# A change to a kernel

A Trainium2 kernel in raw Bass. Each change is traced through the code before it is run; then its result is given, and at the end why.

## The inputs

From the reference program:

~~~python
D_MODEL = 1024
BATCH = 1
SEQ = 512
DEPTH = 1
BRANCH_WIDTH = D_MODEL
N_BRANCH = 3
EPS = 1e-6
NEG_INF = -1e30
FORCED = 1e4
LRU_WIDTH = BRANCH_WIDTH
LRU_BLOCKS = 8
LRU_BLOCK = LRU_WIDTH // LRU_BLOCKS
CONV_WIDTH = 4
LRU_C = 8.0
NSA_HEADS = 16
NSA_KV_HEADS = 4
NSA_GROUP = NSA_HEADS // NSA_KV_HEADS
NSA_HEAD_DIM = BRANCH_WIDTH // NSA_HEADS
NSA_WIDTH = NSA_HEADS * NSA_HEAD_DIM
CMP_BLOCK = 32
CMP_STRIDE = 16
CMP_HIDDEN = 256
SLC_BLOCK = 64
SLC_TOP_N = 8
SLC_Q_BLOCK = 64
WINDOW = 256
Q_BLOCK = 128
GLA_HEADS = 4
GLA_KEY_WIDTH = D_MODEL // 2
GLA_VALUE_WIDTH = BRANCH_WIDTH
GLA_DK = GLA_KEY_WIDTH // GLA_HEADS
GLA_DV = GLA_VALUE_WIDTH // GLA_HEADS
GLA_GATE_RANK = 16
GLA_TAU = 16.0
GLA_CHUNK = 32
REL_BUCKETS = 32
REL_MAX_EXACT = 16
REL_MAX_DIST = 128
D_FF = -(-8 * D_MODEL // (3 * 256)) * 256
IN_WIDTH = sum(IN_SIZES)
DEPTH_2 = 2
N_MIXERS = 2
SSD_D_INNER = 2 * D_MODEL
SSD_HEAD_DIM = 64
SSD_N_HEADS = SSD_D_INNER // SSD_HEAD_DIM
SSD_N_GROUPS = 4
def setup_inputs(seed=0):
    out = dict(first_inputs(seed))
    for name, value in second_inputs(seed + 1).items():
        if name != "x":
            out[name + "_2"] = value
    return out
def setup_inputs(seed=0):
    import zlib
    import numpy as np
    out = dict(_drawn_inputs(seed))
    spreads = {}
    factors = {'lru_b_gates': 8.0,
     'ssd_conv_b_2': 8.0,
     'ssd_d_2': 8.0,
     'ssd_norm_w_2': 8.0,
     'moe_b_router_group_2': 8.0,
     'moe_b_router_expert_2': 7.078}
    for name, (base, spread) in spreads.items():
        noise = np.random.default_rng([zlib.crc32(name.encode()), seed]).standard_normal(out[name].shape)
        drawn = base * np.exp(spread * noise) if base else spread * noise
        out[name] = jnp.asarray(drawn.astype(out[name].dtype))
    for name, factor in factors.items():
        out[name] = (out[name] * factor).astype(out[name].dtype)
    return out
~~~

## The kernel

This version passes the check below. Parts that the changes do not touch are left out, as marked.

~~~python
from contextlib import ExitStack, contextmanager
import numpy as np
import concourse.bass as bass
from concourse import mybir
from concourse.bass import ds
F32 = mybir.dt.float32
F32R = mybir.dt.float32r
I32 = mybir.dt.int32
U32 = mybir.dt.uint32
ALU = mybir.AluOpType
ACT = mybir.ActivationFunctionType
AX = mybir.AxisListType.X
P = 128
S = 512
TT = S // P
D = 1024
KD = D // P
EPS = 1e-6
NEG = -1e30
C_LRU_X, C_LRU_G, C_Q, C_KV = 0, 1024, 2048, 3072
C_GATE = C_KV + 1536
C_GLA_Q = C_GATE + 48
C_GLA_K = C_GLA_Q + 512
C_GLA_V = C_GLA_K + 512
# ... lines 25 to 29 left out
CW = 256
class Settle:
    def __init__(self, eng, sem, base=0):
        self.eng, self.sem, self.base, self.n = eng, sem, base, 0
# ... lines 34 to 39 left out
def stage(nc, *names):
    sems = [nc.alloc_semaphore(f"{n}_{nc.next_id()}") for n in names]
    with nc.Block() as block:
        yield block, sems
    for sem in RESTING:
        nc.release_semaphore(sem)
    for sem in sems:
        nc.gpsimd.sem_clear(sem)
    RESTING[:] = sems
def constants(nc, K, A):
    K.ident = nc.alloc_sbuf_tensor("ident", [P, P], F32)
    K.vec = nc.alloc_sbuf_tensor("vec", [P, 2, P], F32)
    rows = nc.alloc_sbuf_tensor("vec_rows", [P, 2, P], F32)
# ... lines 53 to 56 left out
    K.col = {}
# ... lines 58 to 88 left out
def vcol(K, name, i=0, n=1):
    half, at = K.col[name]
    return K.vec[:, half, at + i:at + i + n]
def rms_scale(nc, K, src, dst, width=D):
# ... lines 93 to 113 left out
def to_channels(nc, K, src, dst, n, scale=None, residues=False):
# ... lines 115 to 140 left out
class Pair:
    def __init__(self, mem, nc, name, shape):
        self.hi, self.lo = (mem.enter_context(nc.sbuf_tensor(f"{name}_{part}", shape, F32R)) for part in ("hi", "lo"))
TERMS = (("hi", "hi"), ("hi", "lo"), ("lo", "hi"))
def product(nc, out, a, b, kt, first=0, total=None):
    total = kt if total is None else total
    for k in range(first, first + kt):
        for n, (pa, pb) in enumerate(TERMS):
            last = nc.tensor.matmul(out, a(pa, k), b(pb, k), start=(k == 0 and n == 0), stop=(k == total - 1 and n == len(TERMS) - 1))
    return last
def narrow_product(nc, out, w, x):
    for k in range(KD):
        for n, part in enumerate((x.hi, x.lo)):
            last = nc.tensor.matmul(out, w[:, k, :], part[:, k, :].bitcast(F32), start=(k == 0 and n == 0), stop=(k == KD - 1 and n == 1))
    return last
def part_of(pair, part):
    return pair.hi if part == "hi" else pair.lo
def split(nc, pair, src, n, name):
    with stage(nc, "rounded", "split") as (block, (rounded, is_split)):
        @block.scalar
        def _(act):
            for k in range(n):
                nc.scalar.activation(pair.hi[:, k, :], src[:, k, :], ACT.Copy).then_inc(rounded, 1)
        @block.vector
        def _(dve):
            for k in range(n):
                dve.wait_ge(rounded, k + 1)
                nc.vector.tensor_tensor(pair.lo[:, k, :], src[:, k, :], pair.hi[:, k, :].bitcast(F32), ALU.subtract).then_inc(is_split, 1)
def split_weights(nc, dve, raw, hi, lo, rounded, count):
# ... lines 170 to 224 stand in the diff
        raw = mem.enter_context(nc.sbuf_tensor(f"raw_{nc.next_id()}", [P, SLOTS, D], F32))
        cut = Pair(mem, nc, f"cut_{nc.next_id()}", [P, SLOTS, D])
        with stage(nc, *[f"w_loaded{s}" for s in range(SLOTS)], "w_rounded", "w_split", "products", "done", "kept") as (block, sems):
            w_loaded, (w_rounded, w_split, products, done, kept) = sems[:SLOTS], sems[SLOTS:]
            @block.sync
            def _(sp):
                for k in range(kt):
                    if k >= SLOTS:
                        sp.wait_ge(w_split, k - SLOTS + 1)
                    sp.dma_start(raw[:, k % SLOTS, :], w[k * P:(k + 1) * P, :]).then_inc(w_loaded[k % SLOTS], 16)
            @block.vector
            def _(dve):
                for k in range(kt):
                    s = k % SLOTS
                    dve.wait_ge(w_loaded[s], 16 * (k // SLOTS + 1))
                    if k >= SLOTS:
                        dve.wait_ge(products, k - SLOTS + 1)
                    split_weights(nc, dve, raw[:, s, :], cut.hi[:, s, :], cut.lo[:, s, :], w_rounded, k + 1).then_inc(w_split, 1)
            @block.tensor
            def _(pe):
                for k in range(kt):
                    pe.wait_ge(w_split, k + 1)
                    for t in range(TT):
                        for half in range(2):
                            last = product(nc, K.bank[2 * t + half][:, :], lambda part, k: part_of(x, part)[:, k, t * P:(t + 1) * P],
                                           lambda part, k: part_of(cut, part)[:, k % SLOTS, half * 512:(half + 1) * 512], 1, k, kt)
                            if k == kt - 1 and half == 0:
                                last.then_inc(done, 1)
                        if k == kt - 1:
                            last.then_inc(done, 1)
                    if k < kt - 1:
                        last.then_inc(products, 1)
            @block.scalar
            def _(act):
                for b in range(8):
                    act.wait_ge(done, b + 1)
                    nc.scalar.activation(o[:, b // 2, (b % 2) * 512:(b % 2 + 1) * 512], K.bank[b][:, :], ACT.Copy).then_inc(kept, 1)
def lru(nc, K, A, y):
    with ExitStack() as mem:
        sb = lambda n, s: mem.enter_context(nc.sbuf_tensor(n, s, F32))
# ... lines 265 to 274 stand in the diff
        with stage(nc, "wg_loaded", "convolved", "products", "gated", "exped", "vec_step", "act_step", "rated", "halved", "rooted") as (
                block, (wg_loaded, convolved, products, gated, exped, vec_step, act_step, rated, halved, rooted)):
            @block.sync
            def _(sp):
                sp.dma_start(wg[:, :, :], A.lru_w_gates[0].rearrange("k n c e -> c (k n) e")).then_inc(wg_loaded, 16)
# ... lines 280 to 288 left out
            def _(act):
# ... lines 290 to 293 left out
                nc.scalar.activation(sp8[:, 1, :], vcol(K, "lam", 0, KD), ACT.Relu, scale=-1.0).then_inc(exped, 1)
# ... lines 295 to 347 left out
GW = 640
N_CMP = 31
HD = 64
def rel_bias(nc, K, A):
    K.bias_rows = nc.dram_tensor("bias_rows", (16, GW), F32, kind="Internal").ap()
    oh_dram = nc.inline_tensor(rel_bias_constants(), name="bucket_onehot").ap()
    with ExitStack() as mem:
        sb = lambda n, s: mem.enter_context(nc.sbuf_tensor(n, s, F32))
        oh, table, rows = sb("bucket_oh", [33, GW]), sb("rel_table33", [33, 16]), sb("bias_sb", [16, GW])
        with stage(nc, "loaded", "set", "products", "copied", "stored") as (block, (loaded, is_set, products, copied, stored)):
# ... lines 358 to 361 left out
            def _(sp):
# ... lines 363 to 366 left out
                sp.dma_start(K.bias_rows, rows[:, :]).then_inc(stored, 16)
                sp.wait_ge(stored, 16)
            @block.tensor
            def _(pe):
                pe.wait_ge(loaded, 32)
                for b, (lo, hi) in enumerate(((0, S), (S, GW))):
                    nc.tensor.matmul(K.bank[b][0:16, 0:hi - lo], table[:, :], oh[:, lo:hi], start=True, stop=True).then_inc(products, 1)
            @block.scalar
            def _(act):
# ... lines 376 to 450 stand in the diff
    with ExitStack() as mem:
        sb = lambda n, s: mem.enter_context(nc.sbuf_tensor(n, s, F32))
        qT = sb("nsa_q", [P, 8, S])
        kT = sb("nsa_k", [P, 4, S])
        v = sb("nsa_v", [P, TT, 2 * CW])
        gate = sb("nsa_gate", [P, TT, 48])
        kcT = sb("nsa_kc", [P, 2, N_CMP])
# ... lines 458 to 471 stand in the diff
def backwards(ap):
    (step, n), axes = ap.ap[-1], list(ap.ap[:-1])
    return bass.AP(ap.tensor, ap.offset + step * (n - 1), [*axes, [-step, n]])
def nsa_queries(nc, K, w, qT, gate):
    with ExitStack() as mem:
        wg = mem.enter_context(nc.sbuf_tensor("gate_w", [P, KD, 48], F32))
        raw = mem.enter_context(nc.sbuf_tensor("q_w", [P, KD, 512], F32))
        cut = Pair(mem, nc, "q_cut", [P, KD, 512])
        gateT = mem.enter_context(nc.sbuf_tensor("gateT", [48, S], F32))
        half = KD // 2
        with stage(nc, "g_loaded", "q_loaded", "q_rounded", "q_split", "products", "bank_free") as (
                block, (g_loaded, q_loaded, q_rounded, q_split, products, bank_free)):
            @block.sync
            def _(sp):
                sp.dma_start(wg[:, :, :], w[:, :, C_GATE:C_GATE + 48]).then_inc(g_loaded, 16)
                for gp in range(2):
                    if gp:
                        sp.wait_ge(q_split, 1)
                    for k in range(KD):
                        for a in range(2):
                            first = C_Q + gp * 512 + a * CW
# ... lines 493 to 525 left out
def nsa_attend(nc, K, gp, qT, kT, v, gate, kcT, vc, y):
    UNITS = [(a, i) for a in range(2) for i in range(TT)]
    U = len(UNITS)
    with ExitStack() as mem:
        sb = lambda n, s: mem.enter_context(nc.sbuf_tensor(f"at{gp}_{n}", s, F32))
# ... lines 531 to 541 left out
        with stage(nc, "loaded", "masked", "prepared", "staged", "scored", "biased", "exped", "weighted", "turned", "copied",
# ... lines 543 to 545 left out
            def shape(i):
# ... lines 547 to 549 left out
            def _(sp):
                src = bass.AP(K.bias_rows.tensor, gp * 8 * GW, [[1, P], [GW, 8], [1, S]])
# ... lines 552 to 669 left out
            def _(act):
                act.sem_inc(kept, 1)
                with act.Fori(0, 4) as it:
                    nc.scalar.activation(backwards(q[:, :].rearrange("p (t n) -> p t n", t=TT)),
                                         qT[:, ds(it + gp * 4, 1), :].rearrange("p o (t n) -> p (o t) n", t=TT), ACT.Copy).then_inc(staged, 1)
                    for step in range(U + 2):
# ... lines 676 to 687 left out
                        if step >= 2:
# ... lines 689 to 697 left out
                            nc.scalar.activation(pt[0:ncmp, S + 3 * P:2 * S], K.bank[5][0:ncmp, 3 * P:S], ACT.Copy).then_inc(copied, 1)
                    act.wait_ge(valued, it * U + U)
                    nc.scalar.activation(y[:, ds(it + gp * 4, 1), :].rearrange("p o (t n) -> p (o t) n", t=TT),
                                         backwards(K.bank[6][:, :].rearrange("p (t n) -> p t n", t=TT)), ACT.Copy).then_inc(kept, 1)
GH, GC = 4, 32
# ... lines 703 to 708 left out
def gla(nc, K, A, y):
    w = A.w_in[0].rearrange("(k p) m -> p k m", p=P)
    mask_dram = nc.inline_tensor(chunk_mask(), name="gla_chunk_mask").ap()
    with ExitStack() as mem:
        sb = lambda n, s: mem.enter_context(nc.sbuf_tensor(f"gla_{n}", s, F32))
        qt, kt = sb("qt", [P, GH, S]), sb("kt", [P, GH, S])
        ke = sb("ke", [P, GH, S])
# ... lines 716 to 723 stand in the diff
        state = sb("state", [P, 2, GH, DV])
        o = sb("o", [P, TT, D])
        ss = sb("ss", [P, 2, TT, GH])
        junk = sb("junk", [P, DV])
        with stage(nc, "loaded", "zeroed", "attended", "masked", "turned", "copied", "outer", "updated", "inter", "squared",
                   "kept", "gated", "vec_step", "rooted") as (
                block, (loaded, zeroed, attended, masked, turned, copied, outer, updated, inter, squared, kept, gated, vec_step, rooted)):
# ... lines 731 to 734 left out
            def _(pe):
                for t in range(TT):
                    toks = slice(t * P, (t + 1) * P)
# ... lines 738 to 808 left out
            def _(act):
                nc.scalar.activation(vog[:, :, D:2 * D], vog[:, :, D:2 * D], ACT.Silu).then_inc(gated, 1)
                for t in range(TT):
                    act.wait_ge(turned, t + 1)
                    nc.scalar.activation(keT[:, t % 2].rearrange("p h d -> p (h d)"), K.bank[1][:, :], ACT.Copy).then_inc(copied, 1)
# ... lines 814 to 819 left out
                act.wait_ge(vec_step, 1)
                nc.scalar.activation(ss[:, 0], ss[:, 1], ACT.Sqrt).then_inc(rooted, 1)
        to_channels(nc, K, o, y, KD, lambda k: vcol(K, "gla_norm", k % 2))
def gla_keys(nc, K, A, w, qt, kt, ke, decay):
# ... lines 824 to 831 stand in the diff
                block, (loaded, is_set, lr_ready, lr_kept, products, act_step, logged, vec_step, summed, exped, used)):
            @block.sync
            def _(sp):
                sp.dma_start(wlr[:, :, :], w[:, :, C_GLA_LR:C_GLA_LR + 16]).then_inc(loaded, 16)
# ... lines 836 to 842 left out
            def _(pe):
                pe.wait_ge(loaded, 32)
                narrow_product(nc, K.bank[4][0:16, :], wlr, K.hT).then_inc(lr_ready, 1)
# ... lines 846 to 849 left out
            def _(act):
                done = Settle(act, act_step)
                act.wait_ge(lr_ready, 1)
                nc.scalar.activation(lr[:, :], K.bank[4][0:16, :], ACT.Copy).then_inc(lr_kept, 1)
# ... lines 854 to 866 left out
            def _(dve):
# ... lines 868 to 876 left out
                chunks = lambda x: x[:, :, :].rearrange("p h (n c) -> p (h n) c", c=GC)
# ... lines 878 to 885 left out
def gated(nc, K, tiles, load, n_loads, x_gate, x_value, func, combine, n_combine):
    with ExitStack() as mem:
        raw = mem.enter_context(nc.sbuf_tensor(f"raw_{nc.next_id()}", [P, 2, 2, KD, P], F32))
        cut = Pair(mem, nc, f"cut_{nc.next_id()}", [P, 2, 2, KD, P])
        act_out = mem.enter_context(nc.sbuf_tensor(f"gate_{nc.next_id()}", [P, 2, S], F32))
        with stage(nc, "w_loaded0", "w_loaded1", "asked", "w_rounded", "w_split", "products", "acted", "combined", "vec_step") as (
                block, (w0, w1, asked, w_rounded, w_split, products, acted, combined, vec_step)):
            w_loaded = [w0, w1]
# ... lines 894 to 966 left out
def merge(nc, K, A, y, merged):
    w_gate = A.w_in[0].rearrange("(k p) m -> p k m", p=P)
    with ExitStack() as mem:
        term = mem.enter_context(nc.sbuf_tensor("merge_term", [P, S], F32))
        ypair = Pair(mem, nc, "branch", [P, KD, S])
        for b in range(3):
            def load(sp, weights, m, sem):
                sp.dma_start(weights[:, 0], w_gate[:, :, ds(m * P + (C_MERGE + b * D), P)]).then_inc(sem, 16)
                if b != 1:
                    sp.dma_start(weights[:, 1], A.w_branch[0, b].rearrange("(k p) m -> p k m", p=P)[:, :, ds(m * P, P)]).then_inc(sem, 16)
                    return
                src = A.w_branch[0, b].rearrange("(gp a r d) m -> gp a d r m", gp=2, a=2, r=4)
                for gp in range(2):
                    for a in range(2):
                        sp.dma_start(weights[a * HD:(a + 1) * HD, 1, gp * 4:gp * 4 + 4, :], src[gp, a][:, :, ds(m * P, P)]).then_inc(sem, 16)
# ... lines 982 to 996 left out
        def load(sp, weights, m, sem):
            for side in range(2):
                sp.dma_start(weights[:, side], w[:, :, ds(m * P + side * D_FF, P)]).then_inc(sem, 16)
# ... lines 1000 to 1009 left out
SI = 2048
# ... lines 1011 to 1014 left out
        sb = lambda n, s: mem.enter_context(nc.sbuf_tensor(f"ln_{n}_{nc.next_id()}", s, F32))
# ... lines 1016 to 1054 left out
def ssd_steps(nc, K, A, w, rows):
    csT = K.csT
    with ExitStack() as mem:
        sb = lambda n, s: mem.enter_context(nc.sbuf_tensor(f"dt_{n}", s, F32))
        wdt, vec = sb("w", [P, KD, SH]), sb("vec", [SH, 4])
        e, dt, ecs, keep = (sb(n, [SH, S]) for n in ("e", "dt", "ecs", "keep"))
        with stage(nc, "loaded", "made", "act_step", "vec_step", "turned", "copied", "stepped", "summed", "exped") as (
# ... lines 1062 to 1091 left out
            def _(dve):
# ... lines 1093 to 1100 left out
                chunks = lambda x: x[:, :].rearrange("h (n c) -> h n c", c=P)
# ... lines 1102 to 1104 left out
def ssd_conv(nc, K, xbc, pad):
    n_tiles = xbc.shape[1]
    with nc.sbuf_tensor("conv_acc", [P, 2, S], F32) as acc:
# ... lines 1108 to 1128 left out
def to_tokens(nc, K, src, col, dst, n):
    with stage(nc, "turned", "copied") as (block, (turned, copied)):
        @block.tensor
        def _(pe):
            for k in range(n):
# ... lines 1134 to 1137 left out
                last.then_inc(turned, 1)
        @block.scalar
        def _(act):
            for k in range(n):
                act.wait_ge(turned, k + 1)
                nc.scalar.activation(dst[:, :, (col + k) * P:(col + k + 1) * P], K.bank[k % 8][:, :].rearrange("p (t c) -> p t c", t=TT),
                                     ACT.Copy).then_inc(copied, 1)
def ssd(nc, K, A, o):
    PAD = 3
    w = A.ssd_w_in_2[0].rearrange("(k p) m -> p k m", p=P)
    with ExitStack() as mem:
        sb = lambda n, s: mem.enter_context(nc.sbuf_tensor(f"ssd_{n}", s, F32))
        z = sb("z", [P, TT, SI])
        with ExitStack() as inner:
            sb2 = lambda n, s: inner.enter_context(nc.sbuf_tensor(f"ssd_{n}", s, F32))
            xbc = sb2("xbc", [P, 24, S + PAD])
            rows = sb2("rows", [P, 4, TT, SH])
            K.csT = sb2("csT", [SH, S])
# ... lines 1156 to 1165 stand in the diff
            to_tokens(nc, K, lambda k: xbc[:, k, PAD:], 0, xtok, 20)
            ssd_scan(nc, K, A, xbc[:, :, PAD:], xtok, z, rows)
        with ExitStack() as late:
            yT = Pair(late, nc, "ssd_yT", [P, SI // P, S])
            to_channels(nc, K, z, yT, SI // P, lambda k: vcol(K, "ssd_norm", k))
            project_model(nc, K, A.ssd_w_out_2[0], SI // P, yT, o)
def ssd_scan(nc, K, A, xbc, xtok, z, rows):
    UNITS = [(t, g) for t in range(TT) for g in range(SG)]
    GWID = SE * SP
    with ExitStack() as mem:
        sb = lambda n, s: mem.enter_context(nc.sbuf_tensor(f"scan_{n}", s, F32))
# ... lines 1177 to 1180 left out
        last_dec = sb("last", [P, 2, SE])
# ... lines 1182 to 1305 left out
HID = 512
# ... lines 1307 to 1309 left out
def moe(nc, K, A, layer, o):
    with ExitStack() as mem:
        sb = lambda n, s, dt=F32: mem.enter_context(nc.sbuf_tensor(f"moe{layer}_{n}", s, dt))
# ... lines 1313 to 1317 left out
        K.scattered = nc.alloc_semaphore(f"scattered{layer}")
        K.x_gathered = [nc.alloc_semaphore(f"x_gathered{layer}_{s}") for s in range(2)]
        K.picked = [nc.alloc_semaphore(f"picked{layer}_{n}") for n in range(2 * TT)]
# ... lines 1321 to 1324 left out
    K.x_rows = nc.dram_tensor(f"x_rows{layer}", (S, D), F32, kind="Internal").ap()
    K.y_rows = nc.dram_tensor(f"y_rows{layer}", ((NB + 2) * P, D), F32, kind="Internal").ap()
    tokens_of = nc.dram_tensor(f"tokens_of_rows{layer}", ((NB + 2) * P, 1), F32, kind="Internal").ap()
    with ExitStack() as mem:
        sb = lambda n, s, dt=F32: mem.enter_context(nc.sbuf_tensor(f"rt{layer}_{n}", s, dt))
        xT = sb("xT", [P, KD, S])
# ... lines 1331 to 1334 left out
        before, ones = sb("before", [P, P]), sb("ones", [P, P])
# ... lines 1336 to 1469 left out
def moe_experts(nc, K, A, layer, expert, pairs, idx):
# ... lines 1471 to 1473 left out
    WN = KD * HID
    HALF = WN // 2
    PER_BLOCK = 6
    with ExitStack() as mem:
        sb = lambda n, s, dt=F32: mem.enter_context(nc.sbuf_tensor(f"ex{layer}_{n}", s, dt))
        raw = sb("raw", [P, 3, WN])
        cut = Pair(mem, nc, f"ex{layer}_cut", [P, 2, WN])
        col = sb("col", [P, 2], U32)
        x = sb("x", [P, 2, D])
        xT = Pair(mem, nc, f"ex{layer}_xT", [P, 2, D])
        gate, h = sb("gate", [P, 2, HID]), sb("h", [P, 2, HID])
        hT = Pair(mem, nc, f"ex{layer}_hT", [P, 2, HID])
# ... lines 1486 to 1489 left out
        with stage(nc, "g_loaded", "u_loaded", "d_loaded", "w_rounded", "w_split", "named", "asked", "x_turned", "x_rounded", "x_split",
# ... lines 1491 to 1538 left out
                def multiply(out, rows, weights, tiles, first, total):
                    return product(nc, out, lambda part, k: part_of(rows, part)[:, s, k * P:(k + 1) * P], weights, tiles, first, total)
# ... lines 1541 to 1571 left out
            def _(act):
# ... lines 1573 to 1576 left out
                def round_weights(s, b, which):
                    act.wait_ge(w_loaded[which], b * 16 + 16)
                    for half in range(2):
                        part = slice(half * HALF, (half + 1) * HALF)
# ... lines 1581 to 1618 left out
            def _(dve):
                def split_x(s, b):
                    dve.wait_ge(x_rounded, b + 1)
                    for half in range(2):
                        part = slice(half * 512, (half + 1) * 512)
                        last = nc.vector.tensor_tensor(xT.lo[:, s, part], TX[half][:, :], xT.hi[:, s, part].bitcast(F32), ALU.subtract)
                    last.then_inc(x_split, 1)
                def split_part(which):
                    for half in range(2):
                        part = slice(half * HALF, (half + 1) * HALF)
# ... lines 1629 to 1646 left out
def moe_combine(nc, K, layer, weight, dest, o):
    with nc.sbuf_tensor(f"picked{layer}", [P, 2, TT, D], F32) as picked:
# ... lines 1649 to 1664 left out
AH = 8
AR = 4
ROPE = 16
def attention_constants():
    half = ROPE // 2
# ... lines 1670 to 1683 left out
def rope_tables(nc, A, const, cos, sin):
# ... lines 1685 to 1690 left out
    with ExitStack() as mem:
        posi = mem.enter_context(nc.sbuf_tensor("pos_i", [P, S], I32))
        ang, n, r = (mem.enter_context(nc.sbuf_tensor(f"rope_{x}", [P, S], F32)) for x in ("ang", "n", "r"))
        with stage(nc, "loaded", "vec_step", "reduced", "taken") as (block, (loaded, vec_step, reduced, taken)):
# ... lines 1695 to 1715 left out
            def _(act):
                for k, out in enumerate((sin, cos)):
                    act.wait_ge(reduced, k + 1)
                    nc.scalar.activation(out[:, :], r[:, :], ACT.Sin).then_inc(taken, 1)
def attention(nc, K, A, o):
    w = A.attn_w_qkv_2[0].rearrange("(k p) m -> p k m", p=P)
    HW = AH * HD
    const_dram = nc.inline_tensor(attention_constants(), name="attention_constants").ap()
    with ExitStack() as mem:
        sb = lambda n, s: mem.enter_context(nc.sbuf_tensor(f"dil_{n}", s, F32))
        ores = sb("ores", [P, AR, HW])
        with ExitStack() as inner:
            sb2 = lambda n, s: inner.enter_context(nc.sbuf_tensor(f"dil_{n}", s, F32))
            qk = sb2("qk", [P, 3, 8, S])
            v = sb2("v", [P, 3, TT, HW])
# ... lines 1731 to 1744 stand in the diff
                @block.sync
                def _(sp):
                    sp.dma_start(const[:, :], const_dram).then_inc(loaded, 16)
                    sp.wait_ge(loaded, 16)
            rope_tables(nc, A, const, cos, sin)
            attend_residues(nc, K, const, cos, sin, qk, v, ores)
        oT = Pair(mem, nc, "dil_oT", [P, HW // P, S])
        to_channels(nc, K, ores, oT, HW // P, residues=True)
        project_model(nc, K, A.attn_w_o_2[0], HW // P, oT, o)
def attend_residues(nc, K, const, cos, sin, qk, v, ores):
    UNITS = [(a, r) for a in range(2) for r in range(AR)]
# ... lines 1756 to 1760 left out
    with ExitStack() as mem:
        sb = lambda n, s: mem.enter_context(nc.sbuf_tensor(f"ar_{n}", s, F32))
        src = sb("src", [P, 6, S])
        turned_part = sb("turned", [P, 2, S])
# ... lines 1765 to 1770 left out
        with stage(nc, "taken", "rotated", "vec_step", "prepared", "scored", "biased", "exped", "turned", "copied", "valued", "kept", "masked",
# ... lines 1772 to 1835 left out
            def _(dve):
                dve.sem_inc(kept, 2)
                with dve.Fori(0, AH // 2) as it:
                    done = Settle(dve, vec_step, it * PER)
                    for n in range(6):
                        dve.wait_ge(masked, it * 6 + n + 1)
                        part = turned_part[:, n % 2, :]
# ... lines 1843 to 1877 left out
def second_block(nc, K, A):
    with nc.sbuf_tensor("mix", [P, TT, D], F32) as o:
# ... lines 1880 to 1897 left out
def program(nc, A, out, stop=None):
    RESTING.clear()
    K = Names()
    K.stop = stop
    K.bank = [nc.alloc_psum_tensor(f"bank{i}", [P, S], F32) for i in range(8)]
    K.x = nc.alloc_sbuf_tensor("x_tok", [P, TT, D], F32)
# ... lines 1904 to 1919 left out
def first_block(nc, K, A):
    with ExitStack() as mem:
        sb = lambda n, s: mem.enter_context(nc.sbuf_tensor(n, s, F32))
        K.hT = Pair(mem, nc, "hT", [P, KD, S])
# ... lines 1924 to 1951 left out
    with ExitStack() as mem:
        K.hT = Pair(mem, nc, "h2T", [P, KD, S])
        with nc.sbuf_tensor("h2_tok", [P, TT, D], F32) as h:
# ... lines 1955 to 1966 left out
    arrays, A = {}, Names()
# ... lines 1968 to 1970 left out
        A.__dict__[name] = nc.dram_tensor(f"in_{name}", a.shape, mybir.dt.from_np(a.dtype), kind="ExternalInput").ap()
# ... lines 1972 to 1975 left out
~~~

## The check

Each version is built for the chip and then run in the instruction-level simulator with its race detector on. The run must end, and the outputs must be finite and agree with the reference within bounds. A version can fail by a data race, a semaphore race, a deadlock, NaN or inf, wrong values, a read of memory that it has not written, or a refusal by the build. The simulator fills memory that was never written with NaN and refuses most reads of bytes that still belong to an earlier tile.

## Change 1, to the kernel above

~~~diff
--- before.py
+++ after.py
@@ -170,55 +170,75 @@
     nc.vector.tensor_copy(hi, raw).then_inc(rounded, 1)
     dve.wait_ge(rounded, count)
     return nc.vector.tensor_tensor(lo, raw, hi.bitcast(F32), ALU.subtract)
-def project(nc, K, w, kt, x, chunks, column, tiles, multiply, evacuate):
+class Job:
+    def __init__(self, tiles, load, multiply, evacuate, loads=1):
+        self.tiles, self.load, self.multiply, self.evacuate, self.loads = tiles, load, multiply, evacuate, loads
+def columns(w, column):
+    return lambda sp, raw, i, sem: sp.dma_start(raw, w[:, :, ds(column(i), CW)]).then_inc(sem, 16)
+def channels_job(nc, x, kt, load, evacuate, loads=1):
+    def multiply(bank, weights, m):
+        return product(nc, bank[:, :], lambda part, k: weights(part)[:, k, m * P:(m + 1) * P], lambda part, k: part_of(x, part)[:, k, :], kt)
+    return Job(CW // P, load, multiply, lambda bank, m, i: evacuate(bank[:, :], m, i), loads)
+def tokens_job(nc, x, kt, load, evacuate, rows=lambda t: slice(t * P, (t + 1) * P)):
+    def multiply(bank, weights, t):
+        return product(nc, bank[:, 0:CW], lambda part, k: part_of(x, part)[:, k, rows(t)], lambda part, k: weights(part)[:, k, :], kt)
+    return Job(TT, load, multiply, lambda bank, t, i: evacuate(bank[:, 0:CW], t, i))
+def project(nc, K, kt, jobs, passes=1, lead=()):
+    n = len(jobs)
+    tiles = [job.tiles for job in jobs]
+    assert n % 2 == 0 and len({job.loads for job in jobs}) == 1 and (not lead or [job.tiles for job in lead] == tiles)
+    loads, total = jobs[0].loads, sum(tiles)
+    credit = tiles[-1] + tiles[-2] + 1
+    first = 1 if lead else 0
+    def sweep(eng, run):
+        for c, job in enumerate(lead):
+            run(c, job, 0)
+        if passes == 1:
+            for c, job in enumerate(jobs):
+                run(c, job, first)
+            return
+        with eng.Fori(first, first + passes) as i:
+            for c, job in enumerate(jobs):
+                run(c, job, i)
+    def settled(c, i):
+        return i * total + (credit + sum(tiles[:c]) - tiles[c - 1] - tiles[c - 2])
     with ExitStack() as mem:
         raw = mem.enter_context(nc.sbuf_tensor(f"raw_{nc.next_id()}", [P, 2, kt, CW], F32))
         cut = Pair(mem, nc, f"cut_{nc.next_id()}", [P, 2, kt, CW])
-        with stage(nc, "w_loaded0", "w_loaded1", "w_rounded", "w_split", "products", "bank_free") as (
-                block, (w0, w1, w_rounded, w_split, products, bank_free)):
+        with stage(nc, "w_loaded0", "w_loaded1", "w_rounded", "w_split", "products", "read_out") as (
+                block, (w0, w1, w_rounded, w_split, products, read_out)):
             w_loaded = [w0, w1]
             @block.sync
             def _(sp):
-                for s in range(2):
-                    sp.dma_start(raw[:, s], w[:, :, ds(column(s), CW)]).then_inc(w_loaded[s], 16)
-                if chunks > 2:
-                    with sp.Fori(1, chunks // 2) as i:
-                        for s in range(2):
-                            sp.wait_ge(w_split, i * 2 + s - 1)
-                            sp.dma_start(raw[:, s], w[:, :, ds(column(i * 2 + s), CW)]).then_inc(w_loaded[s], 16)
+                def run(c, job, i):
+                    sp.wait_ge(w_split, i * n + c + 1)
+                    job.load(sp, raw[:, c % 2], i, w_loaded[c % 2])
+                sweep(sp, run)
             @block.vector
             def _(dve):
-                with dve.Fori(0, chunks // 2) as i:
-                    for s in range(2):
-                        dve.wait_ge(w_loaded[s], i * 16 + 16)
-                        dve.wait_ge(products, (i * 2 + s + 1) * tiles)
-                        split_weights(nc, dve, raw[:, s], cut.hi[:, s], cut.lo[:, s], w_rounded, i * 2 + s + 1).then_inc(w_split, 1)
+                def run(c, job, i):
+                    dve.wait_ge(w_loaded[c % 2], i * (n // 2 * 16 * loads) + 16 * loads * (c // 2 + 1))
+                    dve.wait_ge(products, settled(c, i))
+                    split_weights(nc, dve, raw[:, c % 2], cut.hi[:, c % 2], cut.lo[:, c % 2], w_rounded, i * n + c + 1).then_inc(w_split, 1)
+                dve.sem_inc(w_split, 2)
+                sweep(dve, run)
             @block.tensor
             def _(pe):
-                pe.sem_inc(products, 2 * tiles)
-                with pe.Fori(0, chunks // 2) as i:
-                    for s in range(2):
-                        pe.wait_ge(w_split, i * 2 + s + 1)
-                        for m in range(tiles):
-                            b = s * tiles + m
-                            pe.wait_ge(bank_free, i * 2 * tiles + b + 1)
-                            multiply(K.bank[b], lambda part: part_of(cut, part)[:, s], m).then_inc(products, 1)
+                def run(c, job, i):
+                    pe.wait_ge(w_split, i * n + c + 3)
+                    pe.wait_ge(read_out, settled(c, i))
+                    for m in range(job.tiles):
+                        job.multiply(K.bank[c % 2 * TT + m], lambda part: part_of(cut, part)[:, c % 2], m).then_inc(products, 1)
+                pe.sem_inc(products, credit)
+                sweep(pe, run)
             @block.scalar
             def _(act):
-                act.sem_inc(bank_free, 2 * tiles)
-                with act.Fori(0, chunks // 2) as i:
-                    for b in range(2 * tiles):
-                        act.wait_ge(products, (i + 1) * 2 * tiles + b + 1)
-                        evacuate(K.bank[b], b % tiles, i * 2 + b // tiles).then_inc(bank_free, 1)
-def project_channels(nc, K, w, kt, x, chunks, column, evacuate):
-    tiles = CW // P
-    def multiply(bank, weights, m):
-        return product(nc, bank[:, :], lambda part, k: weights(part)[:, k, m * P:(m + 1) * P], lambda part, k: part_of(x, part)[:, k, :], kt)
-    project(nc, K, w, kt, x, chunks, column, tiles, multiply, lambda bank, m, c: evacuate(bank[:, :], c * tiles + m))
-def project_tokens(nc, K, w, kt, x, chunks, column, evacuate, rows=lambda t: slice(t * P, (t + 1) * P)):
-    def multiply(bank, weights, t):
-        return product(nc, bank[:, 0:CW], lambda part, k: part_of(x, part)[:, k, rows(t)], lambda part, k: weights(part)[:, k, :], kt)
-    project(nc, K, w, kt, x, chunks, column, TT, multiply, lambda bank, t, c: evacuate(bank[:, 0:CW], t, c))
+                def run(c, job, i):
+                    for m in range(job.tiles):
+                        act.wait_ge(products, i * total + (credit + sum(tiles[:c]) + m + 1))
+                        job.evacuate(K.bank[c % 2 * TT + m], m, i).then_inc(read_out, 1)
+                act.sem_inc(read_out, credit)
+                sweep(act, run)
 def project_model(nc, K, w, kt, x, o):
     SLOTS = 3
     with ExitStack() as mem:
@@ -265,10 +285,11 @@
         PAD = 3
         xa = sb("lru_xa", [P, KD, S + PAD])
         w = A.w_in[0].rearrange("(k p) m -> p k m", p=P)
-        project_channels(nc, K, w, KD, K.hT, 4, lambda c: c * CW + C_LRU_X,
-                         lambda bank, m: nc.scalar.activation(xa[:, ds(m, 1), PAD:], bank, ACT.Copy))
-        project_channels(nc, K, w, KD, K.hT, 4, lambda c: c * CW + C_LRU_G,
-                         lambda bank, m: nc.scalar.activation(y[:, ds(m, 1), :], bank, ACT.Gelu_apprx_tanh))
+        project(nc, K, KD, [
+            channels_job(nc, K.hT, KD, columns(w, lambda i: i * CW + C_LRU_X),
+                         lambda bank, m, i: nc.scalar.activation(xa[:, ds(i * 2 + m, 1), PAD:], bank, ACT.Copy)),
+            channels_job(nc, K.hT, KD, columns(w, lambda i: i * CW + C_LRU_G),
+                         lambda bank, m, i: nc.scalar.activation(y[:, ds(i * 2 + m, 1), :], bank, ACT.Gelu_apprx_tanh))], passes=4)
         xc, r, gi, u = (sb(f"lru_{n}", [P, KD, S]) for n in ("xc", "r", "i", "u"))
         wg = sb("lru_wg", [P, 2 * KD, P])
         sp8 = sb("lru_sp8", [P, 4, KD])
@@ -376,75 +397,86 @@
                 for b, (lo, hi) in enumerate(((0, S), (S, GW))):
                     act.wait_ge(products, b + 1)
                     nc.scalar.activation(rows[:, lo:hi], K.bank[b][0:16, 0:hi - lo], ACT.Copy).then_inc(copied, 1)
-def compressed(nc, K, A, kind, src, sb, kcT, vc):
-    with ExitStack() as mem:
-        tmp = lambda n, s: mem.enter_context(nc.sbuf_tensor(f"cmp{kind}_{n}", s, F32))
-        w1 = tmp("w1", [P, 32, 256])
-        w2 = tmp("w2", [P, 2, HD])
-        pos_rows, pos = tmp("pos_rows", [32, P]), tmp("pos", [P, 32])
-        withpos = tmp("withpos", [P, 2, 2, S])
-        hid = tmp("hid", [P, 2, 2, 2, N_CMP])
-        with stage(nc, "loaded", "turned", "vec_step", "added", "products", "acted", "outputs", "stored") as (
-                block, (loaded, turned, vec_step, added, products, acted, outputs, stored)):
+def compressed(nc, K, A, src, kcT, vc):
+    J = 16
+    HJ = J // 2
+    NC16 = S // 16
+    with ExitStack() as mem:
+        tmp = lambda n, s: mem.enter_context(nc.sbuf_tensor(f"cmp_{n}", s, F32))
+        w1 = tmp("w1", [P, 2, J, 256])
+        w2 = tmp("w2", [P, 2, 2, HD])
+        pos_rows, pos = tmp("pos_rows", [2 * J, P]), tmp("pos", [P, 2, J])
+        offsets = tmp("offsets", [P, 2, 4, NC16, HJ])
+        withpos = tmp("withpos", [P, 2, 2, 4, NC16, HJ])
+        hid = tmp("hid", [P, 2, 2, 2, 2, N_CMP])
+        with stage(nc, "loaded", "w1_loaded0", "w1_loaded1", "turned", "vec_step", "moved", "added", "products", "acted", "outputs", "stored") as (
+                block, (loaded, w1_loaded0, w1_loaded1, turned, vec_step, moved, added, products, acted, outputs, stored)):
+            w1_loaded = (w1_loaded0, w1_loaded1)
             @block.sync
             def _(sp):
-                for a in range(2):
-                    sp.dma_start(pos_rows[:, a * HD:(a + 1) * HD], A.cmp_pos[0, kind]).then_inc(loaded, 16)
-                for a in range(2):
-                    sp.dma_start(w1[a * HD:(a + 1) * HD, :, :], A.cmp_w1[0, kind].rearrange("(j d) m -> d j m", d=HD)).then_inc(loaded, 16)
-                sp.dma_start(w2[:, :, :], A.cmp_w2[0, kind].rearrange("(h p) d -> p h d", p=P)).then_inc(loaded, 16)
+                sp.dma_start(pos_rows[:, :], A.cmp_pos[0].rearrange("k (j q) d -> (k j) (q d)", q=2)).then_inc(loaded, 16)
+                for kind in range(2):
+                    sp.dma_start(w1[:, kind], A.cmp_w1[0, kind].rearrange("(j p) m -> p j m", p=P)).then_inc(w1_loaded[kind], 16)
+                    sp.dma_start(w2[:, kind], A.cmp_w2[0, kind].rearrange("(h p) d -> p h d", p=P)).then_inc(w1_loaded[kind], 16)
             @block.tensor
             def _(pe):
-                pe.wait_ge(loaded, 80)
-                nc.tensor.transpose(K.bank[0][:, 0:32], pos_rows[:, :], K.ident[0:32, 0:32]).then_inc(turned, 1)
-                pe.wait_ge(added, 4)
-                for h in range(2):
+                pe.wait_ge(loaded, 16)
+                nc.tensor.transpose(K.bank[0][:, 0:2 * J], pos_rows[:, :], K.ident[0:2 * J, 0:2 * J]).then_inc(turned, 1)
+                for kind in range(2):
+                    pe.wait_ge(w1_loaded[kind], 32)
+                    pe.wait_ge(added, 2 * kind + 2)
+                    for h in range(2):
+                        for j in range(J):
+                            half = j // HJ
+                            last = nc.tensor.matmul(K.bank[1 + 2 * kind + h][:, 0:4 * N_CMP].rearrange("p (g c) -> p g c", g=4),
+                                                    w1[:, kind, j, h * P:(h + 1) * P], withpos[:, kind, half, :, half:half + N_CMP, j % HJ],
+                                                    start=(j == 0), stop=(j == J - 1))
+                        last.then_inc(products, 1)
+                for kind in range(2):
+                    pe.wait_ge(acted, 2 * kind + 2)
                     for a in range(2):
-                        rows = slice(a * HD, (a + 1) * HD)
-                        for j in range(32):
-                            last = nc.tensor.matmul(K.bank[1 + 2 * h + a][:, 0:2 * N_CMP].rearrange("p (g c) -> p g c", g=2),
-                                                    w1[rows, j, h * P:(h + 1) * P],
-                                                    withpos[rows, j // 16, :, j:j + 16 * (N_CMP - 1) + 1:16],
-                                                    start=(j == 0), stop=(j == 31))
-                        last.then_inc(products, 1)
-                pe.wait_ge(acted, 4)
-                for a in range(2):
-                    if kind == 0:
-                        for h in range(2):
-                            last = nc.tensor.matmul(K.bank[5 + a][a * HD:(a + 1) * HD, 0:2 * N_CMP], w2[:, h, :],
-                                                    hid[:, h, a, :, :].rearrange("p g c -> p (g c)"), start=(h == 0), stop=(h == 1))
-                    else:
-                        for g in range(2):
+                        if kind == 0:
                             for h in range(2):
-                                last = nc.tensor.matmul(K.bank[5 + a][0:N_CMP, g * HD:(g + 1) * HD], hid[:, h, a, g, :],
-                                                        w2[:, h, :], start=(h == 0), stop=(h == 1))
-                    last.then_inc(outputs, 1)
+                                last = nc.tensor.matmul(K.bank[5 + a][a * HD:(a + 1) * HD, 0:2 * N_CMP], w2[:, kind, h, :],
+                                                        hid[:, kind, h, a, :, :].rearrange("p g c -> p (g c)"), start=(h == 0), stop=(h == 1))
+                        else:
+                            for g in range(2):
+                                for h in range(2):
+                                    last = nc.tensor.matmul(K.bank[(7 + a) % 8][0:N_CMP, g * HD:(g + 1) * HD], hid[:, kind, h, a, g, :],
+                                                            w2[:, kind, h, :], start=(h == 0), stop=(h == 1))
+                        last.then_inc(outputs, 1)
             @block.vector
             def _(dve):
                 done = Settle(dve, vec_step)
                 dve.wait_ge(turned, 1)
-                done(nc.vector.tensor_copy(pos[:, :], K.bank[0][:, 0:32]))
-                for half in range(2):
-                    for g in range(2):
-                        nc.vector.tensor_tensor(withpos[:, half, g, :].rearrange("p (c j) -> p c j", j=16),
-                                                src[:, g, :].rearrange("p (c j) -> p c j", j=16),
-                                                pos[:, half * 16:(half + 1) * 16].unsqueeze(1).broadcast_to([P, 32, 16]),
-                                                ALU.add).then_inc(added, 1)
+                done(nc.vector.tensor_copy(pos[:, :, :].rearrange("p k j -> p (k j)"), K.bank[0][:, 0:2 * J]))
+                for kind in range(2):
+                    dve.wait_ge(moved, 4 * (kind + 1))
+                    for half in range(2):
+                        shape = [P, 4 * NC16, HJ]
+                        nc.vector.tensor_tensor(withpos[:, kind, half].rearrange("p g c j -> p (g c) j"),
+                                                offsets[:, kind].rearrange("p g c j -> p (g c) j"),
+                                                pos[:, kind, half * HJ:(half + 1) * HJ].unsqueeze(1).broadcast_to(shape), ALU.add).then_inc(added, 1)
             @block.scalar
             def _(act):
-                for h in range(2):
+                for kind in range(2):
                     for a in range(2):
-                        act.wait_ge(products, 2 * h + a + 1)
-                        nc.scalar.activation(hid[:, h, a, :, :].rearrange("p g c -> p (g c)"), K.bank[1 + 2 * h + a][:, 0:2 * N_CMP],
+                        for q in range(2):
+                            nc.scalar.activation(offsets[q * HD:(q + 1) * HD, kind, 2 * a:2 * a + 2].rearrange("p g c j -> p g (c j)"),
+                                                 src[a * HD:(a + 1) * HD, 2 * kind:2 * kind + 2, q:S:2], ACT.Copy).then_inc(moved, 1)
+                for kind in range(2):
+                    for h in range(2):
+                        act.wait_ge(products, 2 * kind + h + 1)
+                        nc.scalar.activation(hid[:, kind, h].rearrange("p a g c -> p (a g c)"), K.bank[1 + 2 * kind + h][:, 0:4 * N_CMP],
                                              ACT.Gelu_apprx_tanh).then_inc(acted, 1)
                 for a in range(2):
                     act.wait_ge(outputs, a + 1)
-                    if kind == 0:
-                        nc.scalar.activation(kcT[a * HD:(a + 1) * HD, :, :].rearrange("p g c -> p (g c)"),
-                                             K.bank[5 + a][a * HD:(a + 1) * HD, 0:2 * N_CMP], ACT.Copy).then_inc(stored, 1)
-                    else:
-                        nc.scalar.activation(vc[:, a, :, :].rearrange("c g d -> c (g d)"), K.bank[5 + a][0:N_CMP, 0:2 * HD],
-                                             ACT.Copy).then_inc(stored, 1)
+                    nc.scalar.activation(kcT[a * HD:(a + 1) * HD, :, :].rearrange("p g c -> p (g c)"),
+                                         K.bank[5 + a][a * HD:(a + 1) * HD, 0:2 * N_CMP], ACT.Copy).then_inc(stored, 1)
+                for a in range(2):
+                    act.wait_ge(outputs, a + 3)
+                    nc.scalar.activation(vc[:, a, :, :].rearrange("c g d -> c (g d)"), K.bank[(7 + a) % 8][0:N_CMP, 0:2 * HD],
+                                         ACT.Copy).then_inc(stored, 1)
 def nsa(nc, K, A, y):
     w = A.w_in[0].rearrange("(k p) m -> p k m", p=P)
     rel_bias(nc, K, A)
@@ -458,14 +490,18 @@
         vc = sb("nsa_vc", [N_CMP, 2, 2, HD])
         with ExitStack() as inner:
             cmpT = inner.enter_context(nc.sbuf_tensor("nsa_cmp", [P, 4, S], F32))
-            project_channels(nc, K, w, KD, K.hT, 2, lambda c: c * CW + C_KV,
-                             lambda bank, m: nc.scalar.activation(cmpT[:, ds(m, 1), :], bank, ACT.Copy))
-            for kind in range(2):
-                compressed(nc, K, A, kind, cmpT[:, 2 * kind:2 * kind + 2, :], sb, kcT, vc)
-        project_channels(nc, K, w, KD, K.hT, 2, lambda c: c * 2 * CW + C_KV + 512,
-                         lambda bank, m: nc.scalar.activation(kT[:, ds(m, 1), :], bank, ACT.Copy))
-        project_tokens(nc, K, w, KD, K.hT, 2, lambda c: c * 2 * CW + C_KV + 768,
-                       lambda bank, t, c: nc.scalar.activation(v[:, t, ds(c * CW, CW)], bank, ACT.Copy))
+            jobs = []
+            for c in range(2):
+                jobs.append(channels_job(nc, K.hT, KD, columns(w, lambda i, c=c: C_KV + c * CW),
+                                         lambda bank, m, i, c=c: nc.scalar.activation(cmpT[:, 2 * c + m, :], bank, ACT.Copy)))
+            for c in range(2):
+                jobs.append(channels_job(nc, K.hT, KD, columns(w, lambda i, c=c: C_KV + 512 + c * 512),
+                                         lambda bank, m, i, c=c: nc.scalar.activation(kT[:, 2 * c + m, :], bank, ACT.Copy)))
+            for c in range(2):
+                jobs.append(tokens_job(nc, K.hT, KD, columns(w, lambda i, c=c: C_KV + 768 + c * 512),
+                                       lambda bank, t, i, c=c: nc.scalar.activation(v[:, t, c * CW:(c + 1) * CW], bank, ACT.Copy)))
+            project(nc, K, KD, jobs)
+            compressed(nc, K, A, cmpT, kcT, vc)
         nsa_queries(nc, K, w, qT, gate)
         for gp in range(2):
             nsa_attend(nc, K, gp, qT, kT, v, gate, kcT, vc, y)
@@ -716,8 +752,10 @@
         decay = sb("decay", [P, GH, NC])
         gla_keys(nc, K, A, w, qt, kt, ke, decay)
         vog = sb("vog", [P, TT, 2 * D])
-        project_tokens(nc, K, w, KD, K.hT, 8, lambda c: c * CW + C_GLA_V,
-                       lambda bank, t, c: nc.scalar.activation(vog[:, t, ds(c * CW, CW)], bank, ACT.Copy))
+        project(nc, K, KD, [
+            tokens_job(nc, K.hT, KD, columns(w, lambda i, c=c: i * (2 * CW) + (C_GLA_V + c * CW)),
+                       lambda bank, t, i, c=c: nc.scalar.activation(vog[:, t, ds(i * (2 * CW) + c * CW, CW)], bank, ACT.Copy))
+            for c in range(2)], passes=4)
         mask = sb("mask", [P, P])
         attm = sb("attm", [P, 2, GH, P])
         keT = sb("keT", [P, 2, GH, P])
@@ -824,8 +862,10 @@
     with ExitStack() as mem:
         sb = lambda n, s: mem.enter_context(nc.sbuf_tensor(f"glak_{n}", s, F32))
         qk = sb("qk", [P, 2 * GH, S])
-        project_channels(nc, K, w, KD, K.hT, 4, lambda c: c * CW + C_GLA_Q,
-                         lambda bank, m: nc.scalar.activation(qk[:, ds(m, 1), :], bank, ACT.Copy))
+        project(nc, K, KD, [
+            channels_job(nc, K.hT, KD, columns(w, lambda i, c=c: i * (2 * CW) + (C_GLA_Q + c * CW)),
+                         lambda bank, m, i, c=c: nc.scalar.activation(qk[:, ds(i * 4 + 2 * c + m, 1), :], bank, ACT.Copy))
+            for c in range(2)], passes=2)
         wlr, lr, wa2 = sb("wlr", [P, KD, 16]), sb("lr", [16, S]), sb("wa2", [16, GH * P])
         b, e, la, keep = (sb(n, [P, GH, S]) for n in ("b", "e", "la", "keep"))
         with stage(nc, "loaded", "set", "lr_ready", "lr_kept", "products", "act_step", "logged", "vec_step", "summed", "exped", "used") as (
@@ -1156,10 +1196,14 @@
             with ExitStack() as early:
                 K.hT = xT = Pair(early, nc, "ssd_xT", [P, KD, S])
                 to_channels(nc, K, K.x, xT, KD)
-                project_channels(nc, K, w, KD, xT, 12, lambda c: c * CW + SI,
-                                 lambda bank, m: nc.scalar.activation(xbc[:, ds(m, 1), PAD:], bank, ACT.Copy))
-                project_tokens(nc, K, w, KD, xT, 8, lambda c: c * CW,
-                               lambda bank, t, c: nc.scalar.activation(z[:, t, ds(c * CW, CW)], bank, ACT.Copy))
+                project(nc, K, KD, [
+                    channels_job(nc, xT, KD, columns(w, lambda i, c=c: i * (2 * CW) + (SI + c * CW)),
+                                 lambda bank, m, i, c=c: nc.scalar.activation(xbc[:, ds(i * 4 + 2 * c + m, 1), PAD:], bank, ACT.Copy))
+                    for c in range(2)], passes=6)
+                project(nc, K, KD, [
+                    tokens_job(nc, xT, KD, columns(w, lambda i, c=c: i * (2 * CW) + c * CW),
+                               lambda bank, t, i, c=c: nc.scalar.activation(z[:, t, ds(i * (2 * CW) + c * CW, CW)], bank, ACT.Copy))
+                    for c in range(2)], passes=4)
                 ssd_steps(nc, K, A, w, rows)
             ssd_conv(nc, K, xbc, PAD)
             xtok = sb2("xtok", [P, TT, SI + SG * SN])
@@ -1731,14 +1775,22 @@
             with ExitStack() as early:
                 xT = Pair(early, nc, "dil_xT", [P, KD, S])
                 to_channels(nc, K, K.x, xT, KD)
-                for g in range(3):
-                    for part in range(2):
-                        project_channels(nc, K, w, KD, xT, 2, lambda c: c * CW + (g * 3 + part) * HW,
-                                         lambda bank, m: nc.scalar.activation(qk[:, g, ds(m + 4 * part, 1), :], bank, ACT.Copy,
-                                                                              scale=1.0 if part else HD ** -0.5))
-                    rows = (lambda t: slice(t * P, (t + 1) * P)) if g == 0 else (lambda r: slice(r, S, AR))
-                    project_tokens(nc, K, w, KD, xT, 2, lambda c: c * CW + (g * 3 + 2) * HW,
-                                   lambda bank, t, c: nc.scalar.activation(v[:, g, t, ds(c * CW, CW)], bank, ACT.Copy), rows)
+                def group_jobs(rows):
+                    jobs = []
+                    for part in range(3):
+                        for c in range(2):
+                            load = columns(w, lambda i, first=part * HW + c * CW: i * (3 * HW) + first)
+                            if part < 2:
+                                jobs.append(channels_job(nc, xT, KD, load, lambda bank, m, i, part=part, c=c: nc.scalar.activation(
+                                    qk[:, i, 4 * part + 2 * c + m, :] if isinstance(i, int) else
+                                    qk[:, ds(i, 1), 4 * part + 2 * c + m, :].rearrange("p o n -> p (o n)"),
+                                    bank, ACT.Copy, scale=1.0 if part else HD ** -0.5)))
+                            else:
+                                jobs.append(tokens_job(nc, xT, KD, load, lambda bank, t, i, c=c: nc.scalar.activation(
+                                    v[:, i, t, c * CW:(c + 1) * CW] if isinstance(i, int) else
+                                    v[:, ds(i, 1), t, c * CW:(c + 1) * CW].rearrange("p o n -> p (o n)"), bank, ACT.Copy), rows))
+                    return jobs
+                project(nc, K, KD, group_jobs(lambda r: slice(r, S, AR)), passes=2, lead=group_jobs(lambda t: slice(t * P, (t + 1) * P)))
             const = sb2("const", [P, P + 1 + AR * S + 2 * P])
             cos, sin = sb2("cos", [P, S]), sb2("sin", [P, S])
             with stage(nc, "loaded") as (block, (loaded,)):
~~~

### Trace

1. The hunks in order.
- Projection core: `project`, `project_channels` and `project_tokens` give way to `Job`, `channels_job`, `tokens_job` and a new `project`. It touches `raw`/`cut` slots `c % 2`, banks `c % 2 * TT + m`, and semaphores `w_loaded0/1`, `w_rounded`, `w_split`, `products`, `read_out`.
- `lru`: two jobs, 4 passes, into `xa` and `y`.
- `compressed`: both kinds in one stage, with new `offsets`, `withpos`, `w1` and `hid` shapes and semaphores `w1_loaded0/1` and `moved`; banks 0 to 7.
- `nsa`: six jobs, one pass, into `cmpT`, `kT`, `v`.
- `gla`: two token jobs, 4 passes. `gla_keys`: two channel jobs, 2 passes.
- `ssd`: 6 passes of channel jobs, then 4 of token jobs.
- `attention`: six jobs, 2 passes plus a lead.

2. Loading in `project`, with the `lru` call: n=2, tiles=[2,2], total=4, credit=2+2+1=5, passes=4. DVE does `dve.sem_inc(w_split, 2)`. SP waits `i * n + c + 1`, that is 1, 2, 3, 4 ... 8. The value 3 needs one split done, so the load of chunk 2 into raw slot 0 follows split 0. The last value, 8, needs six splits, which covers chunk 5, the last user of slot 1. Chunk 7's raw load is therefore ordered. `w_loaded` values at i=0, 1, 3 are 16, 32, 64 per slot, and each next load follows the split of the earlier one, so no two DMAs in flight share a slot's semaphore. For n=6 the term is `16 * (c // 2 + 1)`, giving 16, 32, 48. Raw loading closes.

3. Does the DVE wait protect `cut`? The line is `dve.wait_ge(products, settled(c, i))`, with `return i * total + (credit + sum(tiles[:c]) - tiles[c - 1] - tiles[c - 2])`. PE adds `credit`=5 at the start and then 1 per tile, so products = 5 + finished tiles.
- i=0, c=0: 0 + (5+0-2-2) = 1; met by the initial credit.
- i=0, c=1: index c-2 is -1; 5+2-2-2 = 3; met by the credit.
- i=1, c=0: 4+1 = 5; met with zero finished tiles.
- i=1, c=1: 4+3 = 7; met with 2 finished tiles.
- i=3, c=1: 12+3 = 15; met with 10 finished tiles.

Chunk 2 rewrites `cut` slot 0, which chunk 0's two tiles read. Its write needs products at 7; the wait asks for 5. Chunk 7 rewrites the slot read by chunk 5, whose last tile is number 12; the wait accepts 10. The bound releases the slot one whole job early at every trip.

4. Comparison with the removed arithmetic: `pe.sem_inc(products, 2 * tiles)` and `(i * 2 + s + 1) * tiles`. With tiles=2, chunk 2 waited for 6 with an initial 4, so 2 finished tiles were required. The new form demands 0. The difference is one job's tiles, so this is not a re-encoding of the same bound.

5. Can another path order DVE's chunk 2 split behind PE's chunk 0 reads? The split also waits on `w_loaded[0]` at 32. That DMA follows SP's wait on `w_split` at 3, which DVE itself raises after split 0. SP waits for nothing from PE. `w_rounded` is raised and awaited by DVE. No edge runs from PE's matmuls into this write except `products`, and the credit meets that wait. PE's wait `w_split >= i * n + c + 3` orders its reads after the split, but not the next split after its reads.

The accesses are `nc.vector.tensor_copy(hi, raw)` into `cut.hi[:, 0]`, then the `tensor_tensor` into `cut.lo[:, 0]`, against matmuls reading `part_of(cut, part)[:, 0]`. The Trainium skill says engines run in parallel and synchronize only through semaphores. Each tile of chunk 0 is 8*3=24 matmuls of 512 columns, so PE has 48 of them to run. This is an unordered write against reads.

6. PSUM: ACT adds 5 to `read_out`, then 1 per evacuation. PE waits `read_out >= settled(c, i)` before writing banks `c % 2 * TT + m`. For chunk 2 that value is again 5, which needs zero evacuations, while bank 0 may still hold chunk 0's result or be under ACT's read. Chunk 0's copy needs only products at 6. PE's `start=True` write to bank 0 is not ordered with ACT's copy. The skill's PSUM page names TensorE write against ScalarE read on one bank and quadrant as a collision. This is a second unordered pair of the same kind.

7. The six-job call in `nsa` has tiles [2,2,2,2,4,4], credit 9, total 20. c=2: 9+4-2-2 = 9, zero finished, though 2 are needed. c=4: 9+8-4 = 13, 4 finished, though 6 are needed. c=5: 9+12-4-2 = 15, 6 finished, though 8 are needed. The same shortfall appears with unequal tiles. The lead in `attention` passes i=0 and then starts the loop at 1, so the count continues correctly but keeps the short bound.

8. Does a deadlock come first? The waits are weaker than required, and the initial credits let chunks 0 and 1 proceed. ACT's first wait is 5+0+0+1 = 6, reached by PE's first tile. Its last in `lru` is 12+5+2+2 = 21, equal to 5+16. All are reachable.

9. `compressed` layout: `offsets` row q*64+d takes token 2*(8c+j)+q = 16c+2j+q, and `w1` row j*128+q*64+d is (2j+q)*64+d, so they match. `half:half + N_CMP` moves to chunk c+1 for j from 8 to 15, which covers tokens 16 to 31 of the block. Position rows: k stride 2048 = 16*128, so `(k j)` merges; the transpose gives [128,32]. `moved` reaches 4 then 8, as `4 * (kind + 1)` asks; `added` reaches 2 then 4. Each `w1_loaded` semaphore gets two DMAs and is waited at 32, the full sum.

10. `compressed` banks: kind 0 products use 1 and 2, kind 1 uses 3 and 4; outputs use 5, 6, 7 and 0. Bank 0 held the transposed positions, whose DVE read precedes `added`, and PE has waited on `added` before writing there. `outputs` 1 to 4 match ACT's waits. No fault here.

11. Space: `compressed` holds w1 32768 + w2 1024 + pos_rows 512 + pos 128 + offsets 8192 + withpos 16384 + hid 1984 = 60992 bytes, about 17.5 KiB more than before. The allocations around it in `first_block` are left out, so the total cannot be formed. No operand shape shows a build refusal: ACT's `offsets` copies start at partitions 0 or 64, and the matmul output is 124 columns.

12. Weighing: the slot reuse in `project` is short by one job for both `cut` (DVE against PE) and the banks (PE against ACT). It arises on the third chunk of every call with more than two chunks, whatever the schedule, because no edge exists. Wrong values could follow, but the unordered accesses are met first. The forecast is a data race, most likely on `cut` slot 0 at chunk 2 of the first such projection.

Verdict before the run: it fails with a data race (chance of passing: 4 in 100).

### Result

The version failed with a data race.

~~~text
RaceCondition: Single-core race (core 0)
WRITE(cut_268_hi) without proper synchronization with prior op READ(cut_268_hi) which is PE instruction #36, but this WRITE is only synchronized with PE instructions through #34.
Prior Instruction I-358 :  PE Matmult out=[dt.float32@bank0_set:[[512, 128], [1, 512]]] in=[dt.float32r@hT_lo_set:[[4096, 128], [1, 512]], dt.float32r@cut_268_hi_set:[[4096, 128], [1, 128]]] start_tensor_calc=False stop_tensor_calc=False tile_size=(128, 128) tile_position=(0, 0) 
Current Instruction I-321 : DVE TensorCopy wait:S[products_273]>=R[DVE_tmp_318] out=[dt.float32r@cut_268_hi_set:[[4096, 128], [1, 2048]]] in=[dt.float32@raw_267_set:[[4096, 128], [1, 2048]]]  update:S[w_rounded_271]++1
~~~

## Trying a fix

Step 3 found this: DVE I-321 rewrites `cut_268_hi` after a `products_273` bound that leaves PE I-358 (#36) uncovered, since synchronization reaches only #34. `settled` must stop subtracting `tiles[c - 2]`; DVE and PE share it, so this also mends step 6's bank reuse.

~~~diff
--- before.py
+++ after.py
@@ -202,5 +202,5 @@
                 run(c, job, i)
     def settled(c, i):
-        return i * total + (credit + sum(tiles[:c]) - tiles[c - 1] - tiles[c - 2])
+        return i * total + (credit + sum(tiles[:c]) - tiles[c - 1])
     with ExitStack() as mem:
         raw = mem.enter_context(nc.sbuf_tensor(f"raw_{nc.next_id()}", [P, 2, kt, CW], F32))
~~~

In `lru`, chunk 2 now waits for 7, credit 5 plus two tiles, and chunk 7 for 17, which is twelve tiles. Jobs 0 and 1 ask for at most the credit, so startup should not deadlock; later waits need only job c - 2. The six-job call and the lead keep the same rule. No buffer grows. The remaining risk is a later fault hidden by the early stop, likely in `compressed`, whose printed layouts and counts agree. Chance of passing: 90 in 100.

The patched version passed the check.

The run confirms that, with `tiles[c - 2]` no longer subtracted, the race is gone and the simulator reports no other fault; the patched version was not run on a chip. The patch cures the fault and keeps the whole change: a chunk's split may still overlap the products of the chunk before it. `settled` serves both DVE and PE, so no other place needs mending. The bank half was not tested alone.

## Why change 1 failed

The deciding rule, from the code, is that a slot of `cut` may be rewritten only after every tile of the job two back has finished, and a bank only after its last result has been copied out. Before the change, `(i * 2 + s + 1) * tiles` over a credit of `2 * tiles` gave that order for `cut`, and the `bank_free` wait gave it bank by bank. The patched `read_out` wait is coarser: it asks for all the copies of the job two back before the first tile. A chip would be harmed too: the Trainium skill says engines run in parallel and are ordered only by semaphores (not run).

The trace in hindsight. Step 3 decided it, with steps 4 and 5 closing the alternatives. Step 7's waits and finished-tile counts for the six-job call also hold.

One number in step 7 is false: the tiles [2,2,2,2,4,4] sum to 16, not 20. That call makes one pass at i=0, so `i * total` is zero and the error changes none of its waits.

Step 6 named a second fault, the early bank release through `read_out`. The message does not report it. The patched version lacks it: in `lru` at i=1, c=0 PE waits for 7 over a credit of 5, so two evacuations must have finished. The pass also settles step 11's open space total for the build. No run shows the bank collision.

To carry over. When a double-buffer wait is rewritten with an initial credit, subtract that credit from the awaited value at the first reuse of a slot and check that the remainder covers the last use of that slot; for `cut` that is every tile of the job two back. The credit enters both sides and cancels, so subtracting a second job's tiles from the awaited value releases the slot a job early.
